# A change to a kernel

A Trainium2 kernel in raw Bass. Each change is traced through the code before it is run; then its result is given, and at the end why.

## The inputs

From the reference program:

~~~python
D_MODEL = 1024
BATCH = 1
SEQ = 1024
DEPTH = 2
DEC_BATCH = 8
DEC_SEQ = 1
PAST_LEN = 1024
PAGE_SIZE = 128
N_A = DEPTH // 2
N_B = DEPTH - N_A
M_HEADS = 4
M_DK = 128
M_DV = 256
M_CHUNK = 64
M_IN = 2 * M_HEADS * M_DK + 2 * M_HEADS * M_DV + 2 * M_HEADS
D_FF = 2816
CONV_W = 3
MLA_HEADS = 16
Q_LORA = 384
KV_LORA = 256
QK_NOPE = 64
QK_ROPE = 32
V_HEAD = 64
ROPE_THETA = 10000.0
Q_BLOCK = 128
ATT_SCALE = (QK_NOPE + QK_ROPE) ** -0.5
EPS = 1e-6
kernel_name = 'yoco_mlstm_mla_convffn_adaln_step'
~~~

The reference program's inputs, by name, type and shape:

~~~text
x_prompt: float32 [1, 1024, 1024]
x_sample: float32 [8, 1, 1024]
state_mlstm_C: float32 [1, 8, 4, 128, 256]
state_mlstm_n: float32 [1, 8, 4, 128]
state_mlstm_m: float32 [1, 8, 4]
state_conv: float32 [2, 8, 2, 2816]
cache_ckv: float32 [80, 128, 256]
cache_kpe: float32 [80, 128, 32]
page_table: int32 [8, 8]
c_prompt: float32 [1, 1024]
c_sample: float32 [8, 1024]
g_norm1: float32 [2, 1024]
g_norm2: float32 [2, 1024]
w_ada: float32 [2, 1024, 6144]
b_ada: float32 [2, 6144]
w_up: float32 [2, 1024, 5632]
w_conv: float32 [2, 3, 2816]
b_conv: float32 [2, 2816]
w_down: float32 [2, 2816, 1024]
w_m_in: float32 [1, 1024, 3080]
b_m_gates: float32 [1, 8]
g_m_head: float32 [1, 4, 256]
w_m_out: float32 [1, 1024, 1024]
g_kv_in: float32 [1024]
w_ada_kv: float32 [1024, 2048]
b_ada_kv: float32 [2048]
w_dkv: float32 [1024, 288]
g_kv: float32 [256]
w_uk: float32 [256, 16, 64]
w_uv: float32 [256, 16, 64]
w_dq: float32 [1, 1024, 384]
g_q: float32 [1, 384]
w_uq: float32 [1, 384, 1536]
w_o: float32 [1, 1024, 1024]
g_final: float32 [1024]
~~~

## The kernel

This version passes the check below. Parts that the changes do not touch are left out, as marked.

~~~python
from contextlib import ExitStack, contextmanager
import concourse.bass as bass
from concourse import mybir
F32 = mybir.dt.float32
F32R = mybir.dt.float32r
I32 = mybir.dt.int32
ALU = mybir.AluOpType
ACT = mybir.ActivationFunctionType
AX = mybir.AxisListType
P = 128
D = 1024
KT = D // P
SEQ = 1024
NS = 8
NT = SEQ + NS
CH = NT // 3
NC9 = NS + 1
HEADS = 4
DV = 256
NCK = SEQ // P
NF = 2816 // P
EPS = 1e-6
MH = 16
KVL = 256
ATT_SCALE = float(64 + 32) ** -0.5
SH1, SC1, GT1, SH2, SC2, GT2 = 0, 8, 16, 24, 32, 40
MODL = 48
SHKV, SCKV = 96, 104
NMOD = 112
G_HEAD, GPH = 4, 3
# ... lines 31 to 37 stand in the diff
U_PAIR = U_DQ + 3
UPP = 6
U_FF1 = U_PAIR + 4 * UPP
T_N0 = 0
# ... lines 42 to 48 stand in the diff
T_N2 = T_FF0 + FF_FILLS
T_DKV = T_N2 + 1
T_DQ = T_DKV + 3
# ... lines 52 to 54 left out
GS = 4
# ... lines 56 to 104 left out
class Steps:
    def __init__(self, eng, sem):
        self.eng, self.sem, self.base, self.k, self.i, self.per = eng, sem, 0, 0, None, 0
    def done(self, ins):
        ins.then_inc(self.sem, 1)
        self.k += 1
    def sync(self):
        at = self.base + self.k
        self.eng.wait_ge(self.sem, at if self.i is None else self.i * self.per + at)
    def link(self, ins):
        self.done(ins)
        self.sync()
# ... lines 117 to 119 left out
        self.k, self.per = 0, per
# ... lines 121 to 129 left out
def program(nc, t, ctx):
# ... lines 131 to 134 left out
    def slot(T):
        s = 3 * (T % 2)
        return ps[:, s:s + 3, 0:CH]
    def flat(T, n, off=0):
        o = 1536 * (T % 2) + off
        return psf[:, o:o + n]
    START, LIMIT = 16512, 229344
    class Region:
        def __init__(self, at):
            self.at = at
        def __call__(self, name, shape, dt=F32):
            n = 4
            for d in shape[1:]:
                n *= d
            n = (n + 31) // 32 * 32
            out = nc.alloc_sbuf_tensor_at(name, shape, dt, offset=self.at)
            self.at += n
            assert self.at <= LIMIT, (name, self.at, LIMIT)
            return out
    R = Region(START)
    x = R("x", [P, KT, NT])
    raw = [R(f"w_raw{j}", [P, KT, P]) for j in range(2)]
    hi = [R(f"w_hi{j}", [P, KT, P], F32R) for j in range(2)]
    lo = [R(f"w_lo{j}", [P, KT, P], F32R) for j in range(2)]
# ... lines 159 to 166 left out
    ident = R("ident", [P, P])
    ones = R("ones", [P, P])
    nsm = R("norm_samples", [P, KT, NS])
    eps = R("eps", [P, 1])
    tmp = R("x_samples_add", [P, KT, NS])
    ln_now = R("ln_now", [P, 1])
    BASE = R.at
    R = Region(BASE)
    hnh_m, hnl_m = R("hn_head_m", [P, KT, NT], F32R), R("hn_rest_m", [P, KT, NT], F32R)
# ... lines 176 to 186 stand in the diff
    o_bc = R.at
    bc = R("row_bcast", [P, 2, NT])
    cs = R("state_s", [P, NS, DV])
    caug = R("state_p", [P, DV + 1])
# ... lines 191 to 195 left out
    kiw, prod = R("kiw", [P, NS]), R("prod", [P, NS])
    vs = R("v_rows", [NS, DV])
    sd, sh, sq2 = R("s_den", [P, 2, NS]), R("s_h", [P, 2, NS]), R("s_sq", [P, 2, NS])
    sv, hv, hd = R("s_var", [P, 2, NS]), R("h_var", [P, 3, NCK]), R("h_den", [P, 2, NCK])
# ... lines 200 to 214 left out
    M = dict(hnh=hnh_m, hnl=hnl_m, qT=nbuf_m[:, 0:NT], kT=nbuf_m[:, NT:2 * NT],
             vT=nbuf_m[:, 2 * NT:4 * NT].rearrange("p (j n) -> p j n", j=2),
             of=nbuf_m[:, 0:2 * NT].rearrange("p (j n) -> p j n", j=2),
             so=nbuf_m[:, 2 * NT:4 * NT].rearrange("p (j n) -> p j n", j=2),
             dm=dm, p=p_, wk=wk, qw=qw, oh=oh, ol=ol, hs=hs, va=va, bc=bc, cs=cs, caug=caug, ns=ns_,
             bs=bs, cols=cols, colh=colh, cmask=cmask, kiw=kiw, prod=prod, vs=vs, sd=sd, sh=sh,
             sq2=sq2, sv=sv, hv=hv, hd=hd, gh=gh, ghl=ghl, bg=bg, m0=m0, mp=mp, g=g_, li=li, lf=lf,
             m=m_, b=b_, t3=t3, rows=rows, reset=reset, tmp=tmp,
             act_per=22, dve_per=PER["dve_m"])
    B0 = dict(hnh=hnh_m, hnl=hnl_m, acc=acc_m, rstd=rstd_m,
              sq=[nbuf_m[:, 0:1024], nbuf_m[:, 1024:2048]],
              xr=nbuf_m[:, 0:2048].rearrange("p (j n) -> p j n", j=2),
              hf=nbuf_m[:, 2048:4096].rearrange("p (j n) -> p j n", j=2))
# ... lines 228 to 237 stand in the diff
    def ffn_buffers(n):
        R = Region(BASE)
        d = {}
        d["hnh"], d["hnl"] = R(f"hn_head_f{n}", [P, KT, NT], F32R), R(f"hn_rest_f{n}", [P, KT, NT], F32R)
# ... lines 242 to 258 left out
    R = Region(BASE)
    B1 = dict(F0, sq=[R(f"norm_squares_f0{k}", [P, SEQ]) for k in range(2)], acc=R("norm_sum_f0", [P, NT]))
    R = Region(BASE)
# ... lines 262 to 285 left out
    R = Region(o_L)
    sq_l = [R(f"norm_squares_l{k}", [P, SEQ]) for k in range(2)]
    B2 = dict(BL, sq=sq_l, acc=R("norm_sum_l", [P, NT]))
    R = Region(o_L)
# ... lines 290 to 312 left out
    R = Region(Q.at)
# ... lines 314 to 356 left out
    w_split = sem("w_split")
# ... lines 358 to 361 left out
    a_free = sem("a_free")
    act_step = sem("act_step")
    dve_step = sem("dve_step")
    full = sem("full")
# ... lines 366 to 383 left out
    samp_dve = sem("samp_dve")
    c_full = sem("c_full")
    c_upd = sem("c_upd")
# ... lines 387 to 389 left out
    hho_ready = sem("hho_ready")
# ... lines 391 to 400 left out
    oh_ready = sem("oh_ready")
# ... lines 402 to 441 left out
    a0_loaded = [sem(f"a0_loaded{g}") for g in range(G_HEAD)]
    free = [sem("free0"), sem("free1")]
    kv_loaded = [[sem(f"kv_loaded{b}{s}") for s in range(GS)] for b in range(2)]
    A = Steps(nc.scalar, act_step)
    def fl(eng, T, i=0, tper=0):
        eng.wait_ge(full, T + 1 + i * tper)
    def ev(eng, T, i=0, tper=0):
        eng.wait_ge(free[T % 2], T // 2 + 1 + i * (tper // 2))
# ... lines 450 to 459 stand in the diff
        pool, s = nc.gpsimd, ring(u + per)
        pool.wait_ge(w_loaded[u % 2], (u // 2 + 1) * 16 + i * (per // 2 * 16))
        if free_fill is not None:
            fl(pool, free_fill, i, tper)
        for k in range(0, n, 2):
            ins = pool.tensor_tensor(hi[s][:, k:k + 2, :], raw[u % 2][:, k:k + 2, :],
                                     ones[:, :].unsqueeze(1).to_broadcast([P, 2, P]), ALU.mult)
        ins.then_inc(w_head, 1)
        pool.wait_ge(w_head, u + 1 + i * per)
        for k in range(0, n, 2):
            ins = pool.tensor_tensor(lo[s][:, k:k + 2, :], raw[u % 2][:, k:k + 2, :],
# ... lines 471 to 479 stand in the diff
        at = u + i * per
        nc.sync.dma_start(araw[u % 2][:, :, :], t["ada_units"][bass.ds(at, 1)]
                          .rearrange("a p k c -> p (a k) c")).then_inc(a_loaded[u % 2], 16)
    def pe_ada_units(g, parts, bank, i=0, per=0, before=None):
        pe = nc.tensor
        if 0 in parts and before is not None:
            pe.wait_ge(a_free, before + i * per)
        for a in parts:
            pe.wait_ge(a_loaded[a % 2], (2 * (g - G_HEAD) + a // 2 + 1) * 16 + i * (per * 32))
# ... lines 489 to 497 left out
    def pe_ada_start(g):
        pe = nc.tensor
        if g >= 2:
            pe.wait_ge(a_free, g - 1)
# ... lines 502 to 504 left out
    def dve_ada_rows(g, bank, i=0, per=0):
        nc.vector.wait_ge(a_used, 4 * g + 4 + i * (per * 4))
        nc.vector.tensor_copy(ada_rows[g >= G_FF - 1][:, bank - 6, :], ps[:, bank, :]).then_inc(a_rows, 1)
    def pe_ada_turn(g, bank, i=0, per=0):
        pe = nc.tensor
        pe.wait_ge(a_rows, g + 1 + i * per)
# ... lines 511 to 514 left out
    def dve_ada(g, bank, i=0, per=0):
        dve = nc.vector
        dve.wait_ge(a_turned, g + 1 + i * per)
        at = 4 * g + i * (4 * per)
        dve.tensor_tensor(mod[:, bass.ds(at, 4), :],
                          ps[:, bank, 0:4 * NC9].rearrange("p (n c) -> p n c", c=NC9),
                          b_ada[:, bass.ds(at, 4)].unsqueeze(2).to_broadcast([P, 4, NC9]),
                          ALU.add).then_inc(a_free, 1)
    def products(out, wh, wl, xh, xl, cols, first, last):
        for p_, (w, v) in enumerate(((wh, xh), (wh, xl), (wl, xh))):
# ... lines 525 to 529 left out
    def pe_up(u, i, per, T, tper, xh, xl, wait_k=None, part_used=None, between=None):
        pe, s = nc.tensor, ring(u + per)
        pe.wait_ge(w_split, u + 1 + i * per)
        take(T, i, tper)
        for kt in range(KT):
            if wait_k is not None:
                pe.wait_ge(hn_ready, wait_k + kt)
            mm = products(lambda c: slot(T)[:, c, :], hi[s][:, kt, :], lo[s][:, kt, :],
                          xh[:, kt, :], xl[:, kt, :], THIRDS, kt == 0, kt == KT - 1)
            if part_used is not None and kt < KT - 1:
                mm.then_inc(part_used, 1)
            if between is not None and kt < KT - 1:
                between(kt)
        mm.then_inc(full, 1)
    def pe_up_two(u, T, xh, xl, wait_k, samples=0):
        pe, s = nc.tensor, (ring(u), ring(u + 1))
        pe.wait_ge(w_split, u + 2)
        for g in range(2):
            take(T + g)
        for kt in range(KT):
            pe.wait_ge(hn_ready, wait_k + max(kt, samples))
            for g in range(2):
                mm = products(lambda c: slot(T + g)[:, c, :], hi[s[g]][:, kt, :], lo[s[g]][:, kt, :],
                              xh[:, kt, :], xl[:, kt, :], THIRDS, kt == 0, kt == KT - 1)
# ... lines 554 to 560 stand in the diff
                if m == 0 and tile_ready is not None:
                    tile_ready(j)
                mm = products(lambda c: slot(T + m)[:, c, :], hi[ring(u + per)][:, m, :],
                              lo[ring(u + per)][:, m, :], xh, xl, THIRDS, j == 0, j == len(us) - 1)
            mm.then_inc(full, 1)
    def dve_add_down(T, i, tper, gate, tmp):
        dve = nc.vector
        for m in range(KT):
            fl(dve, T + m, i, tper)
            g = mod[:, gate + m, 0:1]
            v = slot(T + m)
            dve.scalar_tensor_tensor(x[:, m, 0:2 * CH].rearrange("p (c n) -> p c n", n=CH),
                                     v[:, 0:2, :], g,
                                     x[:, m, 0:2 * CH].rearrange("p (c n) -> p c n", n=CH),
                                     ALU.mult, ALU.add)
            dve.scalar_tensor_tensor(x[:, m, 2 * CH:SEQ], v[:, 2, 0:SEQ - 2 * CH], g,
                                     x[:, m, 2 * CH:SEQ], ALU.mult, ALU.add).then_inc(x_done, 1)
            dve.tensor_tensor(tmp[:, m, :], v[:, 2, SEQ - 2 * CH:CH], mod[:, gate + m, 1:NC9],
                              ALU.mult).then_inc(free[(T + m) % 2], 1)
        ev(dve, T + KT - 1, i, tper)
        dve.tensor_tensor(x[:, :, SEQ:NT], x[:, :, SEQ:NT], tmp[:, :, :], ALU.add)\
           .then_inc(x_done, 1)
    def act_squares(n, x_final, B):
        act = nc.scalar
        for k in range(KT):
            x_final(k)
            used = 6 * n + (0 if k < 2 else max(1, k - 2))
            if used:
                act.wait_ge(sq_used, used)
            act.activation(B["sq"][k % 2][:, :], x[:, k, 0:SEQ], ACT.Square).then_inc(sq_ready, 1)
        if n != 3:
            act_squares_samples(x_final)
    def act_squares_samples(x_final):
        x_final(KT)
        nc.scalar.activation(nsm[:, :, :], x[:, :, SEQ:NT], ACT.Square).then_inc(sq_ready, 1)
# ... lines 596 to 629 left out
    def act_rstd(T, width, dst):
# ... lines 631 to 633 left out
        A.link(act.activation(dst, flat(T, NT), ACT.Ln, scale=1.0 / width, bias=eps[:, 0:1]))
        act.activation(dst, dst, ACT.Exp, scale=-0.5).then_inc(free[T % 2], 1)
    def dve_norm_out(n, T, gain, scale_tile, shift_tile, B, S, used=None, keep=False, between=None):
        dve = nc.vector
        hnh, hnl, xr, hf, rstd = B["hnh"], B["hnl"], B["xr"], B["hf"], B["rstd"]
# ... lines 639 to 666 left out
    def act_norm_out(n, shift_tile, B, used=None):
        act = nc.scalar
        for k in range(KT):
# ... lines 670 to 674 left out
            if k >= 2:
                act.wait_ge(hn_ready, 9 * n + k - (used is not None and k <= 4))
# ... lines 677 to 680 left out
            act.activation(B["hnh"][:, k, 0:SEQ], B["hf"][:, k % 2, :], ACT.Copy).then_inc(hf_ready, 1)
# ... lines 682 to 717 left out
    def pe_ffn(n, U, T, F, ada):
        pe = nc.tensor
        hnh, hnl, hh, hl = F["hnh"], F["hnl"], F["hh"], F["hl"]
# ... lines 721 to 749 left out
    def conv_tile(S_dve, F, f, i, T, tper, hbase):
# ... lines 751 to 771 left out
        dve.tensor_tensor(ht[:, f, :].rearrange("p (c n) -> p c n", n=CH),
                          si[:, :].rearrange("p (c n) -> p c n", n=CH), slot(T + 1),
                          ALU.mult).then_inc(free[(T + 1) % 2], 1)
# ... lines 775 to 778 left out
    def dve_ffn(S, n, layer, T, F, gate, ada):
# ... lines 780 to 804 left out
        per = 2 + 14 + 1
# ... lines 806 to 810 left out
    def act_ffn(n, layer, T, F):
        act = nc.scalar
        hbase = 22 * layer
        def tile(f, i, T2, tper, first):
# ... lines 815 to 821 left out
            act.activation(F["aext"][:, f, 2:].rearrange("p (c n) -> p c n", n=CH), slot(T2), ACT.Copy)\
               .then_inc(free[T2 % 2], 1)
# ... lines 824 to 826 left out
            if not first:
                fl(act, T + 13 - 12, i, 12)
            act.activation(F["hh"][:, f, :], F["htmp"][:, f, :], ACT.Copy).then_inc(hh_ready, 1)
        for f in range(2):
            tile(f, 0, T + 2 * f, 0, True)
        with act.Fori(1, 11) as i:
# ... lines 833 to 841 stand in the diff
        for k in range(4):
            load_unit(U_HEAD + k)
            if k:
                for a in range(2):
                    load_ada(4 * G_HEAD + 2 * (k - 1) + a)
# ... lines 847 to 852 left out
        def head_loads(h):
            rs = t["row_scratch"][bass.ds(h, 1)]
            sp.dma_start(bc[:, :, :], rs[:, 0:2, :].to_broadcast([P, 2, NT])).then_inc(head_loaded, 16)
            sp.dma_start(bs[:, :], rs[:, 2, SEQ:NT].to_broadcast([P, NS])).then_inc(head_loaded, 16)
# ... lines 857 to 860 left out
        def head_outs(h):
            sp.dma_start(t["C_prompt"][bass.ds(h, 1)].rearrange("h d v -> d (h v)"), M["caug"][:, 0:DV])\
              .then_inc(head_out, 16)
            sp.dma_start(t["n_prompt"][bass.ds(h, 1)].rearrange("h d v -> d (h v)"), M["caug"][:, DV:DV + 1])\
              .then_inc(head_out, 16)
            sp.dma_start(t["C_sample"][bass.ds(h, 1)].rearrange("h b d v -> d (h b) v"), M["cs"][:, :, :])\
# ... lines 867 to 913 stand in the diff
        S.done(dve.memset(t3[:, :], 0.0))
        fl(dve, T_GATES)
        v = slot(T_GATES)
        c3 = lambda a: a.rearrange("p (c n) -> p c n", n=CH)
        S.done(dve.tensor_scalar(c3(li[:, :]), v[0:HEADS], M["bg"][:, 0:1], None, ALU.add))
        dve.tensor_copy(c3(g[:, :]), v[64:64 + HEADS]).then_inc(free[T_GATES % 2], 1)
# ... lines 920 to 934 left out
        ck = lambda a: a.rearrange("p (c n) -> p c n", n=P)
# ... lines 936 to 946 left out
        dve.tensor_copy(M["cols"][:, :, :, :].rearrange("p h q c -> p c q h"),
                        flat(T_COLS, SEQ).rearrange("p (c q z) -> p c q z", c=NCK, z=32)[:, :, 0:3, 0:HEADS])\
           .then_inc(free[T_COLS % 2], 1)
# ... lines 950 to 965 left out
    def pe_mlstm(M):
        pe = nc.tensor
        hnh, hnl = M["hnh"], M["hnl"]
        pe_up_two(U_GATES, T_GATES, hnh, hnl, 2)
        qT, kT, vT, va, p_, wk, qw, ca, hs = (M[n] for n in ("qT", "kT", "vT", "va", "p", "wk", "qw", "caug", "hs"))
        ck = lambda a, c: a[:, c * P:(c + 1) * P]
        def cols():
            pe.wait_ge(rows_ready, 1)
            take(T_COLS)
            for c in range(NCK):
                mm = pe.transpose(flat(T_COLS, 96, c * P), M["t3"][:, c * P:(c + 1) * P], ident[0:96, 0:96])
# ... lines 977 to 1018 stand in the diff
            def sample_rows(g):
# ... lines 1020 to 1041 stand in the diff
                if kt:
                    chunk(kt - 1)
# ... lines 1044 to 1074 stand in the diff
        def head(h):
            T = head_fill(h)
            c3 = lambda a: a.rearrange("p (c n) -> p c n", n=CH)
            def evac(k, dst, func=ACT.Copy, **kw):
                fl(act, T(k), h, TPH)
                act.activation(c3(dst), slot(T(k)), func, **kw).then_inc(free[T(k) % 2], 1)
            evac(0, M["qT"][:, :], scale=float(P) ** -0.5)
            if isinstance(h, int):
                act_rows(M, True)
            evac(1, M["kT"][:, :])
            evac(2, M["vT"][:, 0, :])
# ... lines 1086 to 1099 stand in the diff
                                     scale=M["bc"][:, 1, SEQ + b:SEQ + b + 1])
                if b < NS - 1:
                    A.done(ins)
                else:
# ... lines 1104 to 1117 stand in the diff
            act.wait_ge(hvar_ready, 1 + h)
            act.activation(M["hv"][:, 2, :], M["hv"][:, 1, :], ACT.Sqrt, bias=eps[:, 0:1])\
# ... lines 1120 to 1129 stand in the diff
            head(h)
    def dve_mlstm(S, M):
        dve = nc.vector
        gate_rows(S, M)
        ev(dve, T_COLS)
        def head(h):
            T = head_fill(h)
# ... lines 1137 to 1144 stand in the diff
                if c < NCK - 1:
# ... lines 1146 to 1152 stand in the diff
            q_s, k_s = M["qT"][:, SEQ:NT], M["kT"][:, SEQ:NT]
            S.done(dve.tensor_tensor(M["kiw"][:, :], k_s, bc[:, 0, SEQ:NT], ALU.mult))
            S.link(dve.tensor_tensor(ns[:, :], ns[:, :], bc[:, 1, SEQ:NT], ALU.mult))
            S.link(dve.tensor_tensor(ns[:, :], ns[:, :], M["kiw"][:, :], ALU.add))
            S.done(dve.tensor_tensor(M["prod"][:, :], ns[:, :], q_s, ALU.mult))
# ... lines 1158 to 1174 stand in the diff
                dve.wait_ge(c_upd, c + 1 + 8 * h)
# ... lines 1176 to 1193 stand in the diff
                    else:
                        ins.then_inc(samp_dve, 1)
            S.sync()
            dve.sem_inc(samp_dve, 1)
            hs, hd, hv = M["hs"], M["hd"], M["hv"]
            S.link(dve.scalar_tensor_tensor(hd[:, 0, :], hs[:, :, DV], -1.0, hs[:, :, DV], ALU.mult, ALU.max))
# ... lines 1200 to 1205 left out
            S.link(dve.reciprocal(hd[:, 0, :], hv[:, 2, :]))
            S.link(dve.tensor_tensor(hd[:, 0, :], hd[:, 0, :], hd[:, 1, :], ALU.mult))
            dve.tensor_tensor(hs[:, :, 0:DV], hs[:, :, 0:DV],
                              hd[:, 0, :].unsqueeze(2).to_broadcast([P, NCK, DV]), ALU.mult)\
# ... lines 1210 to 1237 stand in the diff
                ev(dve, T2, h, TPH)
                S.sync()
                dve.sem_inc(of_ready, 1)
            for j in range(2):
# ... lines 1242 to 1255 stand in the diff
    AUG = [slice(96, 104), slice(32, 40)]
    ROT = [slice(64, 96), slice(0, 32)]
    HALF = [slice(0, 64), slice(64, P)]
# ... lines 1259 to 1261 left out
    def ring_take(step):
        F = AT[step]
# ... lines 1264 to 1279 left out
    def pool_split(name, after):
# ... lines 1281 to 1286 left out
        pool.tensor_tensor(h_, r_, ones[:, :].unsqueeze(1).to_broadcast([P, n, P]), ALU.mult).then_inc(w_head, 1)
        pool.wait_ge(w_head, u + 1)
        pool.tensor_tensor(l_, r_, h_.bitcast(F32), ALU.subtract).then_inc(w_split, 1)
    def split_done(eng, name):
        eng.wait_ge(w_split, U_PAIR + UNIT_AT[name] + 1)
# ... lines 1292 to 1368 left out
    def sp_mla():
# ... lines 1370 to 1372 left out
        for pos, name in enumerate(SPLIT_UNITS):
# ... lines 1374 to 1381 left out
            nc.sync.wait_ge(w_split, u - 1)
# ... lines 1383 to 1389 left out
        for r, T, sums in ((3, T_CKN, L["ck_sum"]), (4, T_QN, L["cq_sum"])):
# ... lines 1391 to 1406 left out
    def latent_split(S, T, raw_, tiles, gcol, rstd, xh, xl, first):
# ... lines 1408 to 1412 left out
        for k in range(tiles):
            dve.wait_ge(lat_head, first + k + 1)
# ... lines 1415 to 1417 left out
    def act_latent_raw(T, raw_, tiles):
        act = nc.scalar
        for k in range(tiles):
            fl(act, T + k)
            act.activation(raw_[:, k, :].rearrange("p (c n) -> p c n", n=CH), slot(T + k), ACT.Copy)\
               .then_inc(free[(T + k) % 2], 1)
# ... lines 1424 to 1429 left out
    def dve_latent(S, B, L):
        dve = nc.vector
        T = T_DKV + 2
        cos, sin, ta, tb = L["cos"], L["sin"], L["ta0"], L["tb0"]
        c3 = lambda a: a.rearrange("p (c n) -> p c n", n=CH)
# ... lines 1435 to 1652 left out
    def dve_attention(S, L, N):
# ... lines 1654 to 1667 left out
        def normalize(h):
# ... lines 1669 to 1673 left out
            for half in range(2):
                ins = dve.tensor_tensor(at[HALF[e], :, half, :],
# ... lines 1676 to 1697 left out
        def query_rests(p):
            for e in range(2):
                dve.wait_ge(q_head, 2 * p + e + 1)
                ins = dve.scalar_tensor_tensor(ql[e][HALF[e], :], ring_slot(("queries", p))[HALF[e]], ATT_SCALE,
# ... lines 1702 to 1706 left out
        def key_rests(p):
            for e in range(2):
                dve.wait_ge(k_head, 2 * p + e + 1)
                ins = dve.tensor_tensor(kl[e][HALF[e], :], ring_slot(("keys", p))[HALF[e]],
# ... lines 1711 to 1725 left out
        def evict(step):
            F = AT.get(step)
# ... lines 1728 to 1821 left out
        T = TS["q_latent",]
# ... lines 1823 to 1829 left out
        T = TS["q_turned",]
# ... lines 1831 to 1909 left out
        for p_ in range(8):
# ... lines 1911 to 1928 left out
    def turned_copy(eng, name, Z):
        T = TS[name]
        fl(eng, T)
        dst = Z["kT"][:, 0:SEQ] if name[0] == "rotated" else Z["cT"][name[2]][:, name[3], 0:SEQ]
        ins = eng.tensor_copy(dst, flat(T, SEQ)) if eng is nc.vector else eng.activation(dst, flat(T, SEQ), ACT.Copy)
# ... lines 1934 to 1955 left out
    def dve_samples(S, Z, L, N):
# ... lines 1957 to 1965 left out
        T = TS["q_latent",]
        fl(dve, T)
        dve.tensor_copy(Z["qx"][:, :], flat(T, SEQ)).then_inc(free[T % 2], 1)
        T = TS["q_turned",]
# ... lines 1970 to 1978 left out
                S.done(dve.tensor_copy(Z["kT"][QUARTER[s], SEQ:SEQ + 1], L["kps"][:, at:at + 1]))
# ... lines 1980 to 2000 left out
            dve.tensor_scalar(Z["ol"][:, :], ps[:, 6 + b, 0:KVL], Z["ri"][:, b:b + 1], None, ALU.mult)\
               .then_inc(z_ol, 1)
        def turned_out(b):
            dve.wait_ge(z_ot, b + 1)
            v = ps[:, 6 + b, Z_OT:Z_OT + KVL].rearrange("p (a s w) -> p a s w", a=2, s=GS)[:, :, :, 0:MH]
            for a in range(2):
                ins = dve.tensor_copy(Z["olT"][:, a, :, GS * b:GS * b + GS].rearrange("p h s -> p s h"), v[:, a])
# ... lines 2008 to 2031 left out
        at = Z["at"][:, 0:KT * NS].rearrange("p (k b) -> p k b", b=NS)
# ... lines 2033 to 2149 left out
        S = Steps(dve, dve_step)
# ... lines 2151 to 2189 left out
def kernel(**a):
# ... lines 2191 to 2207 left out
    units = [up(wg)]
# ... lines 2209 to 2228 left out
    for i in range(4):
        for pp in range(2):
            hs = slice(4 * i + 2 * pp, 4 * i + 2 * pp + 2)
# ... lines 2232 to 2244 left out
    ada = [groups(a["w_ada"][0]), groups(a["w_ada"][1]), groups(a["w_ada_kv"]), up(a["w_o"][0])]
# ... lines 2246 to 2292 left out
    ck = tr(r["ckv_out"], (2, 1, 0)).reshape(1032, 256)
# ... lines 2294 to 2301 left out
~~~

## The check

Each version is built for the chip and then run in the instruction-level simulator with its race detector on. The run must end, and the outputs must be finite and agree with the reference within bounds. A version can fail by a data race, a semaphore race, a deadlock, NaN or inf, wrong values, a read of memory that it has not written, or a refusal by the build. The simulator fills memory that was never written with NaN and refuses most reads of bytes that still belong to an earlier tile.

## Change 1, to the kernel above

~~~diff
--- before.py
+++ after.py
@@ -31,7 +31,10 @@
 G_FF = G_HEAD + GPH * HEADS
 U_GATES = 0
 U_HEAD, UPH = 1, 8
-U_FF0 = U_HEAD + HEADS * UPH
+U_LOOP = U_HEAD - 2
+UQ, UK, UW1, UV0, UV1, UW0, UO0, UO1 = range(UPH)
+U_LAST = U_LOOP + HEADS * UPH
+U_FF0 = U_LAST + 2
 FF_UNITS = 3 * NF
 U_DKV = U_FF0 + FF_UNITS
 U_DQ = U_DKV + 3
@@ -42,7 +45,10 @@
 T_GATES = 1
 T_HEAD, TPH = 3, 22
 T_COLS = T_HEAD + 2
-T_N1 = T_HEAD + HEADS * TPH
+K_DOWN, K_TURN, K_QK, K_O0, K_CHUNK, K_O1, K_SAMP, K_HS = 4, 12, 15, 16, 17, 18, 19, 20
+T_LOOP = T_HEAD - KT
+T_LAST = T_LOOP + HEADS * TPH
+T_N1 = T_LAST + KT
 T_FF0 = T_N1 + 1
 TPF = 12
 FF_FILLS = 4 + 10 * TPF + 8
@@ -176,11 +182,14 @@
     o_nbuf = R.at
     nbuf_m = R("norm_buf_m", [P, 4160])
     o_pair = R.at
-    dm, p_ = R("decay", [P, NCK, P]), R("p_m", [P, SEQ])
-    wk, qw = R("wk", [P, NCK, P]), R("qw", [P, SEQ])
-    R.at = o_pair
-    oh, ol = R("o_head", [P, 2, NT], F32R), R("o_rest", [P, 2, NT], F32R)
+    dm, qw = R("decay", [P, NCK, P]), R("qw", [P, SEQ])
+    o_late = R.at
+    p_, wk = R("p_m", [P, SEQ]), R("wk", [P, NCK, P])
+    R.at = o_late
+    ol = R("o_rest", [P, 2, NT], F32R)
+    R.at = o_pair + 16512
     o_hs = R.at
+    oh = Region(o_hs)("o_head", [P, 2, NT], F32R)
     hs = R("h_tokens", [P, NCK, DV + 1])
     o_va = R.at
     va = R("v_aug", [P, NCK, DV + 1])
@@ -228,10 +237,14 @@
     R = Region(LIMIT - 2 * 4 * KT * P)
     hi.append(R("w_hi2", [P, KT, P], F32R))
     lo.append(R("w_lo2", [P, KT, P], F32R))
-    R = Region(o_va)
+    R = Region(o_hs + 8256)
     hi.append(R("w_hi3", [P, KT, P], F32R))
     lo.append(R("w_lo3", [P, KT, P], F32R))
     assert R.at <= o_bc
+    R = Region(o_pair)
+    hi.append(R("w_hi4", [P, KT, P], F32R))
+    lo.append(R("w_lo4", [P, KT, P], F32R))
+    assert R.at <= o_late
     TOP = LIMIT - 2 * 4 * KT * P
     ada_rows.append(Region(TOP - 4096)("ada_rows_f", [P, 2, 512]))
     araw0 = Region(BASE)("ada_raw_start", [P, 4 * G_HEAD, KT, P])
@@ -450,10 +463,10 @@
     def take(T, i=0, tper=0):
         if not (isinstance(i, int) and T // 2 + i * (tper // 2) == 0):
             nc.tensor.wait_ge(free[T % 2], T // 2 + i * (tper // 2))
-    def load_unit(u, i=0, per=0, n=KT):
+    def load_unit(u, i=0, per=0, n=KT, at=0):
         if not (isinstance(i, int) and u + i * per < 2):
             nc.sync.wait_ge(w_split, u - 1 + i * per)
-        at = u + i * per
+        at = u + at + i * per
         nc.sync.dma_start(raw[u % 2][:, 0:n, :], t["w_units"][bass.ds(at, 1), :, 0:n, :]
                           .rearrange("a p k c -> p (a k) c")).then_inc(w_loaded[u % 2], 16)
     def split_unit(u, i, per, free_fill, tper, n=KT):
@@ -471,9 +484,11 @@
                                      hi[s][:, k:k + 2, :].bitcast(F32), ALU.subtract)
         ins.then_inc(w_split, 1)
     def ring(u):
-        if u < U_FF0:
-            return [0, 1, 0, 1, 0, 0, 1, 0, 3][0 if u == U_GATES else 1 + (u - U_HEAD) % UPH]
-        return (u - U_FF0) % 3
+        if u < U_LOOP + UPH:
+            return [0, 1, 0, 1, 0, 0, 1][u]
+        if u < U_LAST:
+            return [4, 0, 3, 1, 0, 1, 0, 1][(u - U_LOOP) % UPH]
+        return [0, 3][u - U_LAST] if u < U_FF0 else (u - U_FF0) % 3
     def load_ada(u, i=0, per=0):
         if not (isinstance(i, int) and u + i * per < 4 * G_HEAD + 2):
             nc.sync.wait_ge(a_used, u - 1 + i * per)
@@ -554,7 +569,7 @@
                 if kt == KT - 1:
                     mm.then_inc(full, 1)
     def pe_down(us, i, per, T, tper, tiles, tile_ready=None):
-        nc.tensor.wait_ge(w_split, us[-1] + 1 + i * per)
+        nc.tensor.wait_ge(w_split, max(us) + 1 + i * per)
         for m in range(KT):
             take(T + m, i, tper)
             for j, (u, (xh, xl)) in enumerate(zip(us, tiles)):
@@ -833,9 +848,13 @@
             for f in range(2):
                 tile(f, i, T + 4 + 10 * f - 12, 12, False)
     def head_fill(h):
-        if isinstance(h, int) and h == 0:
-            return lambda k: T_HEAD + k - (k < 3)
-        return lambda k: T_HEAD + k
+        if isinstance(h, int):
+            return lambda k: T_HEAD + k - (k < 3) if k < K_DOWN else T_LOOP + k
+        return lambda k: T_LOOP + k
+    def head_unit(h, k):
+        if isinstance(h, int):
+            return U_HEAD + {UQ: 0, UK: 1, UV0: 2, UV1: 3, UO0: 4, UO1: 5}[k], 0
+        return U_LOOP + k, UPH
     def sp_mlstm(M):
         sp = nc.sync
         rows, bc, bs = M["rows"], M["bc"], M["bs"]
@@ -867,47 +886,51 @@
               .then_inc(head_out, 16)
             sp.dma_start(t["n_sample"][bass.ds(h, 1)].rearrange("h d b -> d (h b)"), M["ns"][:, :])\
               .then_inc(head_out, 16)
-        def units(h, ks):
-            for k in ks:
-                load_unit(U_HEAD + k, h, UPH)
-        def ada(h, ks):
-            for k in ks:
+        def unit(h, k):
+            load_unit(U_LOOP + k, h, UPH, at={UQ: 2, UK: 2, UW1: -1, UV0: 1, UV1: 1, UW0: -5, UO0: 0, UO1: 0}[k])
+        def ada(h, j):
+            for k in range(2 * j, 2 * j + 2):
                 load_ada(4 * G_HEAD + k, h, 4 * GPH)
-        def rest_of_head(h, ks):
-            for k in ks:
-                units(h, [k])
-                ada(h, range(2 * k - 2, 2 * k))
         head_loads(0)
-        rest_of_head(0, range(4, 7))
-        units(0, [7])
+        for k in range(2):
+            load_unit(U_HEAD + 4 + k)
+            ada(0, 3 + k)
         with sp.Fori(1, HEADS) as h:
-            units(h, range(2))
-            ada(h, range(2))
+            unit(h, UQ)
+            for k in range(2):
+                load_ada(4 * G_HEAD - 2 + k, h, 4 * GPH)
+            unit(h, UK)
+            unit(h, UW1)
             sp.wait_ge(head_free, h)
             head_outs(h - 1)
+            unit(h, UV0)
             sp.wait_ge(head_out, 64 * h)
             head_loads(h)
-            rest_of_head(h, range(2, 7))
-            units(h, [7])
+            ada(h, 0)
+            for j, k in enumerate((UV1, UW0, UO0, UO1)):
+                unit(h, k)
+                ada(h, 1 + j)
+        for k in range(2):
+            load_unit(U_LAST + k)
+        for k in range(2):
+            load_ada(4 * G_HEAD + 4 * GPH * HEADS - 2 + k)
         sp.wait_ge(head_free, HEADS)
         head_outs(HEADS - 1)
         sp.wait_ge(head_out, 64 * HEADS)
     def pool_mlstm():
-        used = [T_HEAD + f for f in (11 - TPH, -1, 0, 1, 3, 2, 8, 9)]
-        used0 = [None, T_GATES, head_fill(0)(0), head_fill(0)(1), head_fill(0)(3), head_fill(0)(2)] + used[6:]
-        def units(h, ks, shift=0):
-            for k in ks:
-                at = used0 if isinstance(h, int) and h + shift == 0 else used
-                split_unit(U_HEAD + shift * UPH + k, h, UPH, at[k] + shift * TPH, TPH)
         split_unit(0, 0, 0, None, 0)
         split_unit(U_HEAD, 0, 0, None, 0)
         split_unit(U_HEAD + 1, 0, 0, T_GATES, 0)
-        units(0, range(2, UPH))
-        units(0, range(2), 1)
-        with nc.gpsimd.Fori(1, HEADS - 1) as h:
-            units(h, range(2, UPH))
-            units(h, range(2), 1)
-        units(HEADS - 1, range(2, UPH))
+        first = head_fill(0)
+        for u, k in ((2, 0), (3, 1), (4, 3), (5, 2)):
+            split_unit(U_HEAD + u, 0, 0, first(k), 0)
+        used = {UQ: K_CHUNK - TPH, UK: K_O0 - TPH, UW1: K_CHUNK - TPH, UV0: K_O1 - TPH, UV1: 1, UW0: 2, UO0: 3,
+                UO1: K_DOWN + KT - 1}
+        with nc.gpsimd.Fori(1, HEADS) as h:
+            for k in range(UPH):
+                split_unit(U_LOOP + k, h, UPH, T_LOOP + used[k], TPH)
+        split_unit(U_LAST, 0, 0, T_LAST - TPH + K_O0, 0)
+        split_unit(U_LAST + 1, 0, 0, T_LAST - TPH + K_CHUNK, 0)
     def gate_rows(S, M):
         dve = nc.vector
         g, li, lf, m, b, rows, t3 = M["g"], M["li"], M["lf"], M["m"], M["b"], M["rows"], M["t3"]
@@ -977,42 +1000,46 @@
             mm.then_inc(full, 1)
         def head(h):
             T = head_fill(h)
-            for k in range(4):
+            for k, unit in enumerate((UQ, UK, UV0, UV1)):
                 if k or not isinstance(h, int):
-                    pe_up(U_HEAD + k, h, UPH, T(k), TPH, hnh, hnl)
+                    u, per = head_unit(h, unit)
+                    pe_up(u, h, per, T(k), TPH, hnh, hnl)
                 if isinstance(h, int) and k == 2:
                     cols()
                 if k == 3:
                     pe_ada_turn(G_HEAD, 6, h, GPH)
                 pe_ada_units(G_HEAD + k // 2, range(2 * (k % 2), 2 * (k % 2) + 2), 6 + k // 2, h, GPH,
                              G_HEAD if k == 0 else None)
-            for k, src in ((4, kT[:, :]), (5, vT[:, 0, :]), (6, vT[:, 1, :])):
-                ev(pe, T(k - 3), h, TPH)
+            if not isinstance(h, int):
+                o_down([U_LOOP + UW0, U_LOOP + UW1], h, UPH, T(K_DOWN), TPH)
+            for n, src in enumerate((kT[:, :], vT[:, 0, :], vT[:, 1, :])):
+                k = K_TURN + n
+                ev(pe, T(1 + n), h, TPH)
                 take(T(k), h, TPH)
                 for c in range(NCK):
                     mm = pe.transpose(flat(T(k), P, c * P), ck(src, c), ident[:, :])
-                if k == 6:
+                if n == 2:
                     for j in range(2):
-                        mm = pe.transpose(flat(T(6), P, 1024 + j * P)[0:NS], vT[:, j, SEQ:NT], ident[:, :])
+                        mm = pe.transpose(flat(T(k), P, 1024 + j * P)[0:NS], vT[:, j, SEQ:NT], ident[:, :])
                 mm.then_inc(full, 1)
             ev(pe, T(0), h, TPH)
-            take(T(7), h, TPH)
+            take(T(K_QK), h, TPH)
             for c in range(NCK):
-                mm = pe.matmul(flat(T(7), P, c * P), ck(kT, c), ck(qT, c), start=True, stop=True)
+                mm = pe.matmul(flat(T(K_QK), P, c * P), ck(kT, c), ck(qT, c), start=True, stop=True)
             mm.then_inc(full, 1)
             pe_ada_turn(G_HEAD + 1, 7, h, GPH)
             def chunk(c):
                 if c == 0:
-                    for k in (4, 5, 6, 7):
+                    for k in range(K_TURN, K_QK + 1):
                         ev(pe, T(k), h, TPH)
                     pe.wait_ge(qw_ready, 1 + h)
-                    take(T(9), h, TPH)
+                    take(T(K_CHUNK), h, TPH)
                 if c >= 2:
                     pe.wait_ge(h_free, c - 1 + 8 * h)
-                H = flat(T(9), DV + 1, 512 * (c % 2))
+                H = flat(T(K_CHUNK), DV + 1, 512 * (c % 2))
                 pe.matmul(H, ck(p_, c), va[:, c, :], start=True, stop=False)
                 pe.wait_ge(c_upd, 1 + c + 8 * h)
-                pe.matmul(flat(T(9), DV + 1, 1024), wk[:, c, :], va[:, c, :], start=True, stop=True)\
+                pe.matmul(flat(T(K_CHUNK), DV + 1, 1024), wk[:, c, :], va[:, c, :], start=True, stop=True)\
                   .then_inc(c_full, 1)
                 mm = pe.matmul(H, ck(qw, c), ca[:, :], start=False, stop=True)
                 mm.then_inc(full if c == NCK - 1 else h_full, 1)
@@ -1020,22 +1047,22 @@
                 pe.wait_ge(samp_dve, 1 + g + 5 * h)
                 for b in range(4):
                     bb = 4 * g + b
-                    mm = pe.matmul(flat(T(11), DV, b * DV), ident[0:NS, bb:bb + 1].to_broadcast([NS, P]),
+                    mm = pe.matmul(flat(T(K_SAMP), DV, b * DV), ident[0:NS, bb:bb + 1].to_broadcast([NS, P]),
                                    M["vs"][:, :], start=True, stop=True)
                 mm.then_inc(samp_pe, 1)
             def sample_products():
                 pe.wait_ge(samp_dve, 4 + 5 * h)
-                pe.matmul(flat(T(11), NS, 1024), ones[:, :], M["prod"][:, :], start=True, stop=True)
+                pe.matmul(flat(T(K_SAMP), NS, 1024), ones[:, :], M["prod"][:, :], start=True, stop=True)
                 for j in range(2):
                     for b in range(NS):
                         o = 1024 + NS + j * NS + b
-                        mm = pe.matmul(flat(T(11), 1, o), M["cs"][:, b, j * P:(j + 1) * P],
+                        mm = pe.matmul(flat(T(K_SAMP), 1, o), M["cs"][:, b, j * P:(j + 1) * P],
                                        qT[:, SEQ + b:SEQ + b + 1], start=True, stop=True)
                 mm.then_inc(samp_pe, 1)
             def sample_squares():
                 pe.wait_ge(samp_dve, 5 + 5 * h)
                 for j in range(2):
-                    mm = pe.matmul(flat(T(11), NS, 1024 + 64), ones[:, :], M["sq2"][:, j, :],
+                    mm = pe.matmul(flat(T(K_SAMP), NS, 1024 + 64), ones[:, :], M["sq2"][:, j, :],
                                    start=(j == 0), stop=(j == 1))
                 mm.then_inc(full, 1)
             def beside_o0(kt):
@@ -1044,31 +1071,35 @@
             def beside_o1(kt):
                 if kt in (0, 2):
                     if kt == 0:
-                        take(T(11), h, TPH)
+                        take(T(K_SAMP), h, TPH)
                     sample_rows(kt // 2)
                 elif kt == 4:
                     sample_products()
                 elif kt == 6:
                     sample_squares()
-            pe_up(U_HEAD + 4, h, UPH, T(8), TPH, hnh, hnl, between=beside_o0)
+            u, per = head_unit(h, UO0)
+            pe_up(u, h, per, T(K_O0), TPH, hnh, hnl, between=beside_o0)
             pe_ada_units(G_HEAD + 2, range(2), 6, h, GPH, G_HEAD + 1)
             chunk(NCK - 2)
             chunk(NCK - 1)
-            pe_up(U_HEAD + 5, h, UPH, T(10), TPH, hnh, hnl, between=beside_o1)
+            u, per = head_unit(h, UO1)
+            pe_up(u, h, per, T(K_O1), TPH, hnh, hnl, between=beside_o1)
             pe_ada_units(G_HEAD + 2, range(2, 4), 6, h, GPH)
             pe.wait_ge(hs_ready, 1 + h)
             for j in range(2):
-                take(T(13 - j), h, TPH)
+                k = K_HS + 1 - j
+                take(T(k), h, TPH)
                 for c in range(NCK):
-                    mm = pe.transpose(flat(T(13 - j), P, c * P), hs[:, c, j * P:(j + 1) * P], ident[:, :])
+                    mm = pe.transpose(flat(T(k), P, c * P), hs[:, c, j * P:(j + 1) * P], ident[:, :])
                 mm.then_inc(full, 1)
-            pe_down([U_HEAD + 6, U_HEAD + 7], h, UPH, T(14), TPH,
-                    [(M["oh"][:, j, :], M["ol"][:, j, :]) for j in range(2)],
-                    lambda j: pe.wait_ge(hho_ready, 1 + j + 2 * h))
             pe_ada_turn(G_HEAD + 2, 6, h, GPH)
+        def o_down(us, h, per, T, tper):
+            pe_down(us, h, per, T, tper, [(M["oh"][:, j, :], M["ol"][:, j, :]) for j in range(2)],
+                    lambda j: pe.wait_ge(hho_ready, j - 1 + 2 * h))
         head(0)
         with pe.Fori(1, HEADS) as h:
             head(h)
+        o_down([U_LAST, U_LAST + 1], HEADS, 0, T_LAST, 0)
     def act_mlstm(M):
         act = nc.scalar
         act_rows(M, False)
@@ -1086,14 +1117,14 @@
             evac(3, M["vT"][:, 1, :])
             act.wait_ge(dm_ready, 1 + h)
             act.activation(M["dm"][:, :, :], M["dm"][:, :, :], ACT.Exp).then_inc(decay_ready, 1)
-            fl(act, T(4), h, TPH)
+            fl(act, T(K_TURN), h, TPH)
             for c in range(NCK):
-                ins = act.activation(M["wk"][:, c, :], flat(T(4), P, c * P), ACT.Copy,
+                ins = act.activation(M["wk"][:, c, :], flat(T(K_TURN), P, c * P), ACT.Copy,
                                      scale=M["colh"][:, 1, c:c + 1])
                 if c < NCK - 1:
                     A.done(ins)
                 else:
-                    ins.then_inc(free[T(4) % 2], 1)
+                    ins.then_inc(free[T(K_TURN) % 2], 1)
             act.wait_ge(head_loaded, 64 + 64 * h)
             for b in range(NS):
                 ins = act.activation(M["cs"][:, b, :], M["cs"][:, b, :], ACT.Copy,
@@ -1104,14 +1135,14 @@
                     ins.then_inc(cs_scaled, 1)
             for c in range(NCK):
                 if c == NCK - 2:
-                    evac(8, M["so"][:, 0, :], ACT.Sigmoid)
+                    evac(K_O0, M["so"][:, 0, :], ACT.Sigmoid)
                 if c < NCK - 1:
                     act.wait_ge(h_full, c + 1 + 7 * h)
                 else:
-                    fl(act, T(9), h, TPH)
-                A.link(act.activation(M["hs"][:, c, 0:DV], flat(T(9), DV, 512 * (c % 2)), ACT.Square,
+                    fl(act, T(K_CHUNK), h, TPH)
+                A.link(act.activation(M["hs"][:, c, 0:DV], flat(T(K_CHUNK), DV, 512 * (c % 2)), ACT.Square,
                                       accum_out=M["hv"][:, 0, c:c + 1]))
-                act.activation(M["hs"][:, c, :], flat(T(9), DV + 1, 512 * (c % 2)), ACT.Copy)\
+                act.activation(M["hs"][:, c, :], flat(T(K_CHUNK), DV + 1, 512 * (c % 2)), ACT.Copy)\
                    .then_inc(h_free, 1)
             act.activation(M["hv"][:, 1, :], M["hv"][:, 0, :], ACT.Sqrt, scale=1.0 / DV)\
                .then_inc(hsq_ready, 1)
@@ -1120,10 +1151,12 @@
                .then_inc(hdev_ready, 1)
             act.wait_ge(samp_var, 1 + h)
             act.activation(M["sv"][:, 1, :], M["sv"][:, 0, :], ACT.Sqrt).then_inc(samp_dev, 1)
-            fl(act, T(11), h, TPH)
-            act.activation(c3(M["so"][:, 1, :]), slot(T(10)), ACT.Sigmoid).then_inc(free[T(10) % 2], 1)
+            fl(act, T(K_SAMP), h, TPH)
+            act.activation(c3(M["so"][:, 1, :]), slot(T(K_O1)), ACT.Sigmoid).then_inc(free[T(K_O1) % 2], 1)
             for j in range(2):
                 act.wait_ge(of_ready, j + 1 + 2 * h)
+                if j == 0:
+                    fl(act, T(K_HS + 1), h, TPH)
                 act.activation(M["oh"][:, j, :], M["of"][:, j, :], ACT.Copy).then_inc(oh_ready, 1)
         head(0)
         with A.loop(1, HEADS, M["act_per"]) as h:
@@ -1137,8 +1170,8 @@
             bc, colh, caug, cs, ns = M["bc"], M["colh"], M["caug"], M["cs"], M["ns"]
             dve.wait_ge(head_loaded, 64 + 64 * h)
             S.link(dve.tensor_copy(colh[:, :, :], M["cols"][:, bass.ds(h, 1), :, :]))
-            S.done(dve.memset(M["va"][:, :, DV:DV + 1], 1.0))
             dve.memset(caug[:, :], 0.0).then_inc(c_upd, 1)
+            ev(dve, T(0), h, TPH)
             for c in range(NCK):
                 ins = dve.scalar_tensor_tensor(M["dm"][:, c, :], bc[:, 0, c * P:(c + 1) * P],
                                                colh[:, 0, c:c + 1], M["cmask"][:, :], ALU.add, ALU.min)
@@ -1146,7 +1179,6 @@
                     S.done(ins)
                 else:
                     ins.then_inc(dm_ready, 1)
-            ev(dve, T(0), h, TPH)
             dve.tensor_tensor(M["qw"][:, :], M["qT"][:, 0:SEQ], bc[:, 1, 0:SEQ], ALU.mult)\
                .then_inc(qw_ready, 1)
             ev(dve, T(1), h, TPH)
@@ -1158,17 +1190,21 @@
             dve_ada_rows(G_HEAD, 6, h, GPH)
             dve_ada(G_HEAD, 6, h, GPH)
             dve_ada_rows(G_HEAD + 1, 7, h, GPH)
+            if not isinstance(h, int):
+                dve_add_down(T(K_DOWN), h, TPH, GT1, M["tmp"])
+            S.done(dve.memset(M["va"][:, :, DV:DV + 1], 1.0))
             for j in range(2):
-                fl(dve, T(5 + j), h, TPH)
+                k = K_TURN + 1 + j
+                fl(dve, T(k), h, TPH)
                 if j:
-                    dve.tensor_copy(M["vs"][:, :], flat(T(6), DV, 1024)[0:NS]).then_inc(samp_dve, 1)
+                    dve.tensor_copy(M["vs"][:, :], flat(T(k), DV, 1024)[0:NS]).then_inc(samp_dve, 1)
                 dve.tensor_copy(M["va"][:, :, j * P:(j + 1) * P],
-                                flat(T(5 + j), SEQ).rearrange("p (c n) -> p c n", n=P))\
-                   .then_inc(free[T(5 + j) % 2], 1)
-            fl(dve, T(7), h, TPH)
+                                flat(T(k), SEQ).rearrange("p (c n) -> p c n", n=P))\
+                   .then_inc(free[T(k) % 2], 1)
+            fl(dve, T(K_QK), h, TPH)
             dve.wait_ge(decay_ready, 1 + h)
-            dve.tensor_tensor(M["p"][:, :], flat(T(7), SEQ), M["dm"][:, :, :].rearrange("p c n -> p (c n)"),
-                              ALU.mult).then_inc(free[T(7) % 2], 1)
+            dve.tensor_tensor(M["p"][:, :], flat(T(K_QK), SEQ), M["dm"][:, :, :].rearrange("p c n -> p (c n)"),
+                              ALU.mult).then_inc(free[T(K_QK) % 2], 1)
             dve_ada(G_HEAD + 1, 7, h, GPH)
             for c in range(NCK):
                 dve.wait_ge(c_full, c + 1 + 8 * h)
@@ -1176,18 +1212,18 @@
                 if c < NCK - 1:
                     dve.wait_ge(h_full, c + 1 + 7 * h)
                 else:
-                    fl(dve, T(9), h, TPH)
+                    fl(dve, T(K_CHUNK), h, TPH)
                     dve.wait_ge(h_free, NCK + 8 * h)
                 w = bc[:, 1, (c + 1) * P - 1:(c + 1) * P]
-                dve.scalar_tensor_tensor(caug[:, :], caug[:, :], w, flat(T(9), DV + 1, 1024),
+                dve.scalar_tensor_tensor(caug[:, :], caug[:, :], w, flat(T(K_CHUNK), DV + 1, 1024),
                                          ALU.mult, ALU.add)\
-                   .then_inc(c_upd if c < NCK - 1 else free[T(9) % 2], 1)
+                   .then_inc(c_upd if c < NCK - 1 else free[T(K_CHUNK) % 2], 1)
             dve.wait_ge(cs_scaled, 1 + h)
             for g in range(2):
                 dve.wait_ge(samp_pe, 1 + g + 3 * h)
                 for b in range(4):
                     bb = 4 * g + b
-                    ins = dve.scalar_tensor_tensor(cs[:, bb, :], flat(T(11), DV, b * DV),
+                    ins = dve.scalar_tensor_tensor(cs[:, bb, :], flat(T(K_SAMP), DV, b * DV),
                                                    M["kiw"][:, bb:bb + 1], cs[:, bb, :], ALU.mult, ALU.add)
                     if b < 3:
                         S.done(ins)
@@ -1210,28 +1246,29 @@
                .then_inc(hs_ready, 1)
             dve.wait_ge(samp_pe, 3 + 3 * h)
             sd, sh = M["sd"], M["sh"]
-            S.link(dve.tensor_copy(sd[:, 1, :], flat(T(11), NS, 1024)))
+            S.link(dve.tensor_copy(sd[:, 1, :], flat(T(K_SAMP), NS, 1024)))
             S.link(dve.scalar_tensor_tensor(sd[:, 0, :], sd[:, 1, :], -1.0, sd[:, 1, :], ALU.mult, ALU.max))
             S.link(dve.tensor_tensor(sd[:, 0, :], sd[:, 0, :], M["bs"][:, :], ALU.max))
             S.link(dve.reciprocal(sd[:, 1, :], sd[:, 0, :]))
-            S.link(dve.tensor_tensor(sh[:, :, :], flat(T(11), 2 * NS, 1024 + NS)
+            S.link(dve.tensor_tensor(sh[:, :, :], flat(T(K_SAMP), 2 * NS, 1024 + NS)
                                      .rearrange("p (j b) -> p j b", b=NS),
                                      sd[:, 1:2, :].to_broadcast([P, 2, NS]), ALU.mult))
             dve.tensor_tensor(M["sq2"][:, :, :], sh[:, :, :], sh[:, :, :], ALU.mult).then_inc(samp_dve, 1)
-            fl(dve, T(10), h, TPH)
-            dve.tensor_scalar(M["sv"][:, 0, :], flat(T(11), NS, 1024 + 64), 1.0 / DV, EPS, ALU.mult, ALU.add)\
+            fl(dve, T(K_O1), h, TPH)
+            dve.tensor_scalar(M["sv"][:, 0, :], flat(T(K_SAMP), NS, 1024 + 64), 1.0 / DV, EPS, ALU.mult, ALU.add)\
                .then_inc(samp_var, 1)
+            dve_ada_rows(G_HEAD + 2, 6, h, GPH)
             dve.wait_ge(samp_dev, 1 + h)
-            dve.reciprocal(sd[:, 1, :], M["sv"][:, 1, :]).then_inc(free[T(11) % 2], 1)
-            ev(dve, T(11), h, TPH)
+            dve.reciprocal(sd[:, 1, :], M["sv"][:, 1, :]).then_inc(free[T(K_SAMP) % 2], 1)
+            ev(dve, T(K_SAMP), h, TPH)
             S.link(dve.tensor_tensor(sh[:, :, :], sh[:, :, :], sd[:, 1:2, :].to_broadcast([P, 2, NS]), ALU.mult))
             S.link(dve.tensor_copy(M["ghl"][:, :], M["gh"][:, bass.ds(h, 1), :]))
             for j in range(2):
-                of, T2 = M["of"], T(13 - j)
-                ev(dve, T(8 + 2 * j), h, TPH)
+                of, T2 = M["of"], T(K_HS + 1 - j)
+                ev(dve, T(K_O0 + 2 * j), h, TPH)
                 S.done(dve.scalar_tensor_tensor(of[:, j, SEQ:NT], sh[:, j, :], M["ghl"][:, j:j + 1],
                                                 M["so"][:, j, SEQ:NT], ALU.mult, ALU.mult))
-                fl(dve, T(12 + j), h, TPH)
+                fl(dve, T(K_HS + j), h, TPH)
                 dve.scalar_tensor_tensor(of[:, j, 0:SEQ], flat(T2, SEQ), M["ghl"][:, j:j + 1],
                                          M["so"][:, j, 0:SEQ], ALU.mult, ALU.mult)\
                    .then_inc(free[T2 % 2], 1)
@@ -1242,14 +1279,13 @@
                 dve.wait_ge(oh_ready, j + 1 + 2 * h)
                 dve.tensor_tensor(M["ol"][:, j, :], M["of"][:, j, :], M["oh"][:, j, :].bitcast(F32),
                                   ALU.subtract).then_inc(hho_ready, 1)
-            dve_ada_rows(G_HEAD + 2, 6, h, GPH)
             dve.sem_inc(head_free, 1)
-            dve.wait_ge(a_free, G_HEAD + 2 + h * GPH)
-            dve_add_down(T(14), h, TPH, GT1, M["tmp"])
             dve_ada(G_HEAD + 2, 6, h, GPH)
+            dve.wait_ge(a_free, G_HEAD + GPH + h * GPH)
         head(0)
         with S.loop(1, HEADS, M["dve_per"]) as h:
             head(h)
+        dve_add_down(T_LAST, 0, 0, GT1, M["tmp"])
     HALVES = [(0, 512), (512, 1024)]
     ROWS = [slice(0, 104), slice(0, P)]
     MAX_ROWS = [slice(0, 96), slice(0, P)]
~~~

### Trace

1. The hunks, in order.
- Constants: `U_LOOP=-1`, `U_LAST=31`, `T_LOOP=-5`, `T_LAST=83` and the `K_*` fill numbers.
- SBUF: `dm`,`qw` at `o_pair`; `p_`,`wk` at `o_late` under `ol`; `oh` at `o_hs` over `hs`; weight slot 3 at `o_hs+8256`, new slot 4 at `o_pair`.
- `load_unit` gains `at`; `ring` changes; `pe_down` waits for `max(us)`.
- `head_fill` and `head_unit` renumber fills and units.
- SP and Pool: order of `w_units` and ada loads, and of splits.
- PE: the down projection of head h-1 moves into head h; a last `o_down` follows.
- ACT: renumbering, plus a wait on `T(K_HS + 1)` before `oh`.
- DVE: the `va` memset, `ev(T(0))`, `dve_ada_rows(G_HEAD + 2)` and `dve_add_down` move.

2. Totals. Loop units are 7..14 for h=1 and 23..30 for h=3; the last two are 31 and 32, so `U_FF0=33`, the old 1+32. Fills: head 0 uses 2,3,4,6 and then 7..16; h=1 uses 17..38; h=3 uses 61..82; the last down uses 83..90. `T_N1=91`, as before. These agree.

3. DRAM index of each unit at h=1. Q: -1+2+8=9 (wanted 1+8). K: 10. W1: 1-1+8=8, the previous head's unit 1+7. V0: 2+1+8=11. V1: 12. W0: 4-5+8=7, the previous 1+6. O0: 13. O1: 14. The last pair is 31 and 32. Correct. For Q, `raw[-1 % 2]` is raw[1], and the split's wait (-1//2+1)*16+64=64 is the fourth odd load (1,3,5,7). Correct.

4. Bytes. `dm` and `qw` take 8192, equal to hi4+lo4, so `R.at <= o_late` holds. `ol` takes 8256 and ends at o_pair+16448, below `o_hs` at +16512. `hs` is 8*257*4=8224, while `oh` is 8256, so `oh` covers the first 32 bytes of `va`. Slot 3 ends at o_hs+16448, exactly the end of `va` and `o_bc`. The asserts pass with equality.

5. Can `va` be written while `oh` or slot 3 is still read? In the loop, the memset and both `va` copies follow `dve_add_down(T(K_DOWN)...)`, whose last fill waits for all the down matmuls. `oh` is written after all chunks and, through `fl(act, T(K_HS + 1), h, TPH)`, after both hs transposes. Slot 3 is filled after `K_CHUNK - TPH`. Closed.

6. Slot 4 lies over `dm` and `qw`. The Pool waits for chunk fill 12 before unit 7; that fill follows the PE's `qw` reads and, through `ev` on K_QK, the DVE's `dm` read. In the next head `ev(dve, T(0), h, TPH)` now precedes the `dm` writes. Closed.

7. Other slots: V0 takes slot 1 after `K_O1 - TPH`. For h=1 that wait is full >= 14. `sample_squares` increments `full` at kt 6, before O1's final increment, so the count alone can be met while the kt=7 weights are read. Is slot 1 overwritten early? The split also needs V0's load, and SP issues it after `sp.wait_ge(head_free, h)`. The DVE gives that after the hs transposes, which follow O1 in PE order. Closed by that wait. V1 follows K, W0 follows V0, O0 follows V1 and O1 follows the last down fill. Units 31 and 32 in slots 0 and 3 follow head 3's O0 and chunk. All match.

8. Ada loads: 16..21, then 22..25; at h=1 26,27, then 28,29, then 30..37; at h=2 38,39; the tail loads 62,63. No gap. Does SP hang on `head_free`? Units 26 and 27 and Q, K, W1 are loaded before it. W1 waits for w_split >= 8, which needs chunk fill 12, and the PE reaches that with units 5 and earlier. DVE's `dve_ada_rows(G_HEAD + 2)` needs units 26,27 used after O1, without a later DVE action. No cycle.

9. `hho_ready`: h=1 waits for 1 and 2; the final call with h=4 waits for 7 and 8. `w_split` waits: W0 gives 4+1+8=13, and the tail 33. Counts hold. The DVE memset stays one `S.done` per head, and the ACT steps remain 7+7+8=22.

10. The moved down projection also removes a wait between heads. Before, the PE waited for `hho_ready` 1 and 2 before the next head's Q. Which data did that protect? `of=nbuf_m[:, 0:2 * NT]`, while `qT=nbuf_m[:, 0:NT]`. So `of[:, 0, :]` and `qT` are the same bytes. Head 0's DVE reads them in `dve.tensor_tensor(M["ol"][:, j, :], M["of"][:, j, :], ...)` at j=0; head 1's ACT writes them in `evac(0, M["qT"][:, :], ...)`.

11. Is that write ordered after the read? ACT's `evac(0)` waits only for full >= 18. ACT's own `oh` copies precede it, but `oh_ready` goes from ACT to DVE, not back. Fill 17 on the PE needs `take`: free[1] >= -3+11=8, met by fills 1,3,...,15. Fill 15 is released by the DVE's `of` write at j=1, before the loop that writes `ol`. It also needs w_split >= 8: unit 7, whose Pool wait is chunk fill 12 and whose load precedes SP's `head_free` wait. Neither reaches past the `ol` subtraction.

12. Does the ada turn order it? The PE's `pe_ada_turn(G_HEAD + 2, 6, h, GPH)` waits for a_rows >= 7. The DVE's `dve_ada_rows(G_HEAD + 2, ...)` formerly stood after the `ol` loop; it now stands after `samp_var`, before `of` is even built. The later increment, `a_free` by `dve_ada(G_HEAD + 2)`, does come after `ol`. The PE waits for it (4+3=7) in `pe_ada_units`, but that call stands after `pe_up` of Q, whose last matmul has already incremented `full`. It therefore orders `evac(1)` (kT over of[1]) and the V evacuations, not `evac(0)`.

13. So the ACT write of qT at h=1,2,3 and the DVE read of of[0] in head h-1 have no semaphore chain. The Q fill is long (8*3*3=72 matmuls), so the DVE would normally be done by then; that is duration, not an order. The Trainium skill's architecture overview says that the engines run independently and synchronise only through semaphores. A late DVE would subtract against a new qT and corrupt `ol`.

14. The remaining places: `bc`, `cs` and `caug` reloads still follow `head_free` and `head_out`. `wk`, `p_` and `hs` are rewritten only after `o_down`, through later fills or `dve_add_down`. `GT1` columns are written in head 0, before the first add.

15. Weighing: numbering, space, slots and progress hold. The one fault is the unordered DVE read of `of[:, 0, :]` against the next head's ACT write of `qT`, left by moving `o_down` and `dve_ada_rows` together. Values would likely be right by timing, so the forecast is a report from the race detector, with some chance that it does not see accesses so far apart.

Verdict before the run: it fails with a data race (chance of passing: 27 in 100).

### Result

The version failed with a data race.

~~~text
RaceCondition: Single-core race (core 0)
WRITE(norm_buf_m_73) without proper synchronization with prior op READ(norm_buf_m_73) which is DVE instruction #121, but this WRITE is only synchronized with DVE instructions through #120.
Prior Instruction I-12931 : DVE TensorTensor wait:S[oh_ready]>=1 out=[dt.float32r@o_rest_78_set:[[2064, 128], [1, 1032]]] in=[dt.float32@norm_buf_m_73_set:[[4160, 128], [1, 1032]], dt.float32@o_head_79_set:[[2064, 128], [1, 1032]]] op=AluOpType.subtract  update:S[hho_ready]++1
Current Instruction I-3399 : ACT Activation wait:S[full]>=R[Activation_tmp_3396] out=[dt.float32@norm_buf_m_73_set:[[4160, 128], [1, 1032]]] in=[dt.float32@ps_set+1536:[[4096, 128], [512, 3], [1, 344]], 0, 0.08838834764831845, 0] func=ActivationFunctionType.Copy  update:S[free1]++1
~~~

## Trying a fix

Steps 10 to 13 found it: DVE #121 is the `ol` subtraction reading `of[:, 0, :]`, and the ACT write scaled by 0.0883 is `evac(0)` into `qT`. Its `full` wait reaches DVE only through #120. ACT needs the subtraction's own `hho_ready` count before `evac(0)`.

~~~diff
--- before.py
+++ after.py
@@ -1110,4 +1110,6 @@
                 fl(act, T(k), h, TPH)
                 act.activation(c3(dst), slot(T(k)), func, **kw).then_inc(free[T(k) % 2], 1)
+            if not isinstance(h, int):
+                act.wait_ge(hho_ready, 2 * h)
             evac(0, M["qT"][:, :], scale=float(P) ** -0.5)
             if isinstance(h, int):
~~~

Each head raises `hho_ready` twice on DVE, so 2, 4 and 6 at h=1, 2, 3 mean that both earlier subtractions are done, and the overlapping `kT` write is covered too. Those subtractions need only ACT's earlier `oh` copies, so no cycle arises. Later increments follow the counted ones on DVE. ACT step counts stay the same. What remains is a second fault in the reordered slots or in left-out lines, a moderate risk. Chance of passing: 82 in 100.

The patched version passed the check.

The run confirms that the race is gone and the counts allow progress; the patched version was not run on a chip. The patch cures the fault. It gives up overlapping the Q evacuation with the j=1 subtraction, though 2h-1 would cover `of[:, 0, :]`. "need only ACT's earlier `oh` copies" is false: the `of` writes before them also wait for PE fills, all of head h-1. A PE wait before Q's last matmul could also serve.

## Why change 1 failed

In the passing kernel `pe_down` stood at the end of `head`, so the PE waited for `hho_ready` before the next head's Q matmul, and ACT's wait on `full` inherited that. A second chain ran through `pe_ada_turn(G_HEAD + 2, 6, h, GPH)`, whose `a_rows` count the DVE raised after the `ol` loop; the change raises it before `of` is built, so that chain was lost too. The rule comes from the Trainium skill's architecture overview: engines run in parallel and synchronise only through semaphores. A chip is exposed too: a late DVE would read the new qT and spoil `ol`.

The trace in hindsight. The forecast was right, and by the true cause. Steps 10 to 13 decided it, and they hold. The patched version, which adds only one ACT wait, supports in the simulator the closures of steps 3 to 9 and 14 on numbering, byte layout, weight slots and progress. Step 15's "Values would likely be right by timing" was a guess; no run shows it, and the race report does not settle it.

To carry over. When a semaphore wait is moved later, or an increment earlier, list what it protected besides the operands of the instructions beside it. Then check that the new writers of every aliased buffer are still ordered after the last old reader, directly or through other waits, and not merely after an earlier instruction of that reader's engine.
